# A change to a kernel

A Trainium2 kernel in raw Bass. Each change is traced through the code before it is run; then its result is given, and at the end why.

## The inputs

From the reference program:

~~~python
D_MODEL = 1024
BATCH = 1
SEQ = 256
DEPTH = 2
N_HEADS_ATTN = 8
HEAD_DIM = 64
N_KV_GROUPS = 2
HEADS_PER_GROUP = N_HEADS_ATTN // N_KV_GROUPS
D_ATTN = N_HEADS_ATTN * HEAD_DIM
D_KV = N_KV_GROUPS * HEAD_DIM
D_CONV = D_MODEL - D_ATTN
CONV_WIDTH = 3
CMP_BLOCK = 32
CMP_STRIDE = 16
CMP_OVERLAP = CMP_BLOCK // CMP_STRIDE
CMP_HIDDEN = 256
SEL_BLOCK = 64
SEL_RATIO = SEL_BLOCK // CMP_STRIDE
N_SELECT = 16
WINDOW = 512
Q_BLOCK = 128
ROPE_THETA = 500000.0
ROPE_DIM = HEAD_DIM // 4
D_FF = 2816
N_GATES = 3 * N_HEADS_ATTN
D_IN_PROJ = D_ATTN + 6 * D_KV + N_GATES + 3 * D_CONV
EPS = 1e-6
NEG_INF = -1e30
FORCE_SCORE = 1e9
MAX_POS_OFFSET = 1024
SCALE = 1.0 / math.sqrt(HEAD_DIM)
DEPTH_2 = 1
GRID_W = 64
CTX_LEN = 256
N_MOD = 6
F_GROUPS = 8
F_GROUP_DIM = 128
F_WIDTH = F_GROUPS * F_GROUP_DIM
D_INNER = 2 * D_MODEL
N_HEADS = D_INNER // HEAD_DIM
N_GROUPS = 4
HEADS_PER_GROUP_2 = N_HEADS // N_GROUPS
D_STATE = 128
BC_WIDTH = N_GROUPS * D_STATE
CONV_K = 5
CHUNK = 128
def setup_inputs(seed=0):
    out = dict(first_inputs(seed))
    for name, value in second_inputs(seed + 1).items():
        if name != "x":
            out[name + "_2"] = value
    return out
def setup_inputs(seed=0):
    import zlib
    import numpy as np
    out = dict(_drawn_inputs(seed))
    spreads = {}
    factors = {'cmp_pe_k': 8.0,
     'cmp_pe_v': 3.398,
     'ctx_2': 8.0,
     'c_ctx_2': 6.061,
     'b_mod_2': 3.707,
     'norm1_w_2': 7.136,
     'norm2_w_2': 3.548,
     'conv_b_2': 8.0,
     'd_skip_2': 64.0,
     'ssd_norm_w_2': 8.0,
     'b_router_2': 8.0,
     'b_gate_up_2': 8.0,
     'b_down_2': 42.027}
    for name, (base, spread) in spreads.items():
        noise = np.random.default_rng([zlib.crc32(name.encode()), seed]).standard_normal(out[name].shape)
        drawn = base * np.exp(spread * noise) if base else spread * noise
        out[name] = __import__('jax').numpy.asarray(drawn.astype(out[name].dtype))
    for name, factor in factors.items():
        out[name] = (out[name] * factor).astype(out[name].dtype)
    return out
~~~

## The kernel

This version passes the check below. Parts that the changes do not touch are left out, as marked.

~~~python
import numpy as np
import concourse.bass as bass
from concourse import mybir
F32 = mybir.dt.float32
F32R = mybir.dt.float32r
I32 = mybir.dt.int32
U32 = mybir.dt.uint32
ALU = mybir.AluOpType
ACT = mybir.ActivationFunctionType
AX = mybir.AxisListType
P = 128
SEQ = 256
MT = SEQ // P
D = 1024
KD = D // P
# ... lines 16 to 42 left out
N_EXP, TOP_K = 32, 4
N_MOD = 6
POOL_HALVES = (*range(2, 9), *range(16, 26))
SLOTS = 64
# ... lines 47 to 68 left out
    def up(self, name, *key):
        step = 16 if name.startswith("dma_") else 1
        sem = self.sem(name)
        count = self.n[SHARED.get(name, name)] = self.n[SHARED.get(name, name)] + step
        if key:
            assert (name, key) not in self.marks, (name, key)
            self.marks[name, key] = count
        return sem, step
    def at(self, name, *key, back=0):
        sem, n = self.sem(name), self.known.get((name, key), 1)
        return sem, self.value(name, n, back)
    def last(self, name):
        return self.sem(name), self.value(name, self.n[SHARED.get(name, name)], 0)
# ... lines 82 to 100 left out
def view(t, off, *dims):
    n = int(np.prod(dims))
    a = t[:, off:off + n]
    if len(dims) == 1:
        return a
    names = "abcd"[:len(dims)]
    return a.rearrange(f"p ({' '.join(names)}) -> p {' '.join(names)}", **dict(zip(names, dims)))
# ... lines 108 to 153 left out
    at, off = {}, 0
    for k, v in c.items():
        at[k] = (off, v.shape[1])
        off += v.shape[1]
    return at, np.concatenate([v.astype(np.float32) for v in c.values()], axis=1)
# ... lines 159 to 175 left out
        self.h, self.k, self.width, self.chunk, self.j, self.buf, self.after = h, k, width, chunk, j, buf, after
class Chunk:
    def __init__(self, c, src, kt, width, slot, before):
        self.c, self.src, self.kt, self.width, self.slot, self.before, self.halves = c, src, kt, width, slot, before, []
        self.j0 = 0
class Kernel:
# ... lines 182 to 191 left out
        self.bank = [nc.alloc_psum_tensor(f"bank{i}", [P, 512], F32) for i in range(8)]
# ... lines 193 to 199 left out
        self.work, self.work_r = self.both("work", WORK)
# ... lines 201 to 204 left out
        self.ident = self.const("ident")
# ... lines 206 to 210 left out
        at = self.nc.sbuf_base
# ... lines 212 to 282 left out
        sp, up = self.nc.sync, self.s.up
# ... lines 284 to 304 left out
    def part(self, half, ring):
        return ring[half.chunk.slot][:, half.j * HALF:half.j * HALF + half.k * half.width]
    def act_split(self, n=1):
        act, at, up = self.nc.scalar, self.s.at, self.s.up
        for half in self.halves[self.act_half:self.act_half + n]:
# ... lines 310 to 319 left out
        dve, at, up = self.nc.vector, self.s.at, self.s.up
        while self.dve_half in self.by_pool:
            self.dve_half += 1
        for half in self.halves[self.dve_half:self.dve_half + n]:
# ... lines 324 to 329 left out
        pool, at, up = self.nc.gpsimd, self.s.at, self.s.up
        half = self.halves[h]
# ... lines 332 to 335 left out
    def pe_take(self, wait=True):
        half = self.halves[self.pe_half]
# ... lines 338 to 355 left out
        pe, at, up = self.nc.tensor, self.s.at, self.s.up
# ... lines 357 to 372 left out
        pe, at, up = self.nc.tensor, self.s.at, self.s.up
# ... lines 374 to 395 left out
        pe, at, up = self.nc.tensor, self.s.at, self.s.up
# ... lines 397 to 412 left out
        self.mm = self.matmul3(self.bank[2 * m + h][:, :], actT, (slice(None), k_at, slice(m * P, (m + 1) * P)),
                               w, (slice(None), k, slice(h * 512, (h + 1) * 512)), k_at == k_first, k_at == k_last)
    def pe_last(self, actT, k0, st, part_ready, inside=None):
        pe, at, up = self.nc.tensor, self.s.at, self.s.up
# ... lines 417 to 441 left out
        act, at, up = self.nc.scalar, self.s.at, self.s.up
# ... lines 443 to 448 left out
        pool, at, up = self.nc.gpsimd, self.s.at, self.s.up
# ... lines 450 to 455 left out
        pool, at, up = self.nc.gpsimd, self.s.at, self.s.up
# ... lines 457 to 462 left out
        act, at, up = self.nc.scalar, self.s.at, self.s.up
# ... lines 464 to 467 left out
        dve, at, up = self.nc.vector, self.s.at, self.s.up
# ... lines 469 to 471 left out
    def pe_turn(self, st, src, kt, waits):
        pe, at, up = self.nc.tensor, self.s.at, self.s.up
        for w in waits:
            pe.wait_ge(*at(*w))
        for q in range(kt // 2):
# ... lines 477 to 479 left out
            for k in (0, 1):
                for m in range(MT):
                    tr = pe.transpose(self.bank[b][:, k * SEQ + m * P:k * SEQ + (m + 1) * P],
# ... lines 483 to 485 left out
        act, at, up = self.nc.scalar, self.s.at, self.s.up
# ... lines 487 to 498 left out
        dve, at, up = self.nc.vector, self.s.at, self.s.up
# ... lines 500 to 512 left out
    def pe_turn_x(self, st, m, h):
        pe, at, up = self.nc.tensor, self.s.at, self.s.up
        pe.wait_ge(*(at("x_new", self.turn_after[st], m, h) if self.turn_after[st] else at("dma_first", 0)))
        for k in range(4):
            tr = pe.transpose(self.bank[4 + 2 * m + h][:, k * P:(k + 1) * P],
# ... lines 518 to 520 left out
        act, at, up = self.nc.scalar, self.s.at, self.s.up
# ... lines 522 to 527 left out
        dve, at, up = self.nc.vector, self.s.at, self.s.up
# ... lines 529 to 536 left out
        act, at, up = self.nc.scalar, self.s.at, self.s.up
# ... lines 538 to 551 left out
        pool, at, up = self.nc.gpsimd, self.s.at, self.s.up
# ... lines 553 to 559 left out
        dve, at, up = self.nc.vector, self.s.at, self.s.up
# ... lines 561 to 592 left out
        at = self.layer * N_LAYER_COLS + LAYER_COLS[name][0]
# ... lines 594 to 602 left out
    def pe_ffn(self, st):
        pe, at, up = self.nc.tensor, self.s.at, self.s.up
# ... lines 605 to 608 left out
        def hidden_turned(i, width):
            pe.wait_ge(*at("hid", st, i, MT - 1))
            for j2 in range(0, width // P, 2):
# ... lines 612 to 615 left out
                for j in (0, 1):
                    for m in range(MT):
                        tr = pe.transpose(self.bank[b][:, j * SEQ + m * P:j * SEQ + (m + 1) * P],
# ... lines 619 to 641 left out
        act, at, up = self.nc.scalar, self.s.at, self.s.up
# ... lines 643 to 696 left out
        dve, at, up = self.nc.vector, self.s.at, self.s.up
# ... lines 698 to 752 left out
        self.before, self.gain, self.next = before, self.gain_of(pre), following
# ... lines 754 to 760 left out
        act, at, up = self.nc.scalar, self.s.at, self.s.up
# ... lines 762 to 768 left out
        for which in range(2):
# ... lines 770 to 773 left out
        dve, at, up, last = self.nc.vector, self.s.at, self.s.up, self.s.last
# ... lines 775 to 788 left out
        for which, quarter in ((0, 0.25), (1, 0.0)):
# ... lines 790 to 806 left out
        dve, up, last = self.nc.vector, self.s.up, self.s.last
# ... lines 808 to 816 left out
    def mixer_views(self):
        at = [0]
        def take(*dims):
            v = view(self.work, at[0], *dims)
            at[0] += int(np.prod(dims))
            return v
# ... lines 823 to 841 left out
        at[0] = scratch
# ... lines 843 to 852 left out
        pool, at, up = self.nc.gpsimd, self.s.at, self.s.up
# ... lines 854 to 874 left out
    def pe_turned(self, srcs, b, name, *key):
        for i, src in enumerate(srcs):
            for m in range(MT):
                tr = self.nc.tensor.transpose(self.bank[b][:, i * SEQ + m * P:i * SEQ + (m + 1) * P], src(m), self.ident)
        tr.then_inc(*self.s.up(name, *key))
    def pe_scores(self, st, i):
        pe, at, up, bank = self.nc.tensor, self.s.at, self.s.up, self.bank
# ... lines 882 to 897 left out
    def pe_turn_p(self, st, i):
        pe, at, up, bank = self.nc.tensor, self.s.at, self.s.up, self.bank
        b, m, g = self.units[i]
        pe.wait_ge(*at("p", st, i))
        for half in range(2):
# ... lines 903 to 906 left out
            for hh in (2 * half, 2 * half + 1):
                for kb in range(m + 1):
                    tr = pe.transpose(bank[4 + half][:, ((hh % 2) * 2 + kb) * P:((hh % 2) * 2 + kb + 1) * P],
# ... lines 910 to 912 left out
        pe, at, up = self.nc.tensor, self.s.at, self.s.up
# ... lines 914 to 924 left out
    def pe_mixer(self, st):
        pe, at, up, bank, ident = self.nc.tensor, self.s.at, self.s.up, self.bank, self.ident
# ... lines 927 to 981 left out
        pe, at, up = self.nc.tensor, self.s.at, self.s.up
# ... lines 983 to 985 left out
        for j, (half, w) in enumerate(self.bg_parts):
# ... lines 987 to 994 left out
    def pe_turn_part(self, st, src, b):
        pe, up = self.nc.tensor, self.s.up
        for q in range(2):
            for k in (0, 1):
                for m in range(MT):
                    tr = pe.transpose(self.bank[b + q][:, k * SEQ + m * P:k * SEQ + (m + 1) * P],
# ... lines 1001 to 1003 left out
        pe, at = self.nc.tensor, self.s.at
# ... lines 1005 to 1008 left out
    def pe_turn_o(self, st, m):
        pe, at, up = self.nc.tensor, self.s.at, self.s.up
# ... lines 1011 to 1014 left out
        for k in range(4):
            tr = pe.transpose(self.bank[6 + k // 2][:, k % 2 * SEQ + m * P:k % 2 * SEQ + (m + 1) * P],
# ... lines 1017 to 1019 left out
        pe, at, up = self.nc.tensor, self.s.at, self.s.up
        pe.wait_ge(*at("p", st, 7))
        pe.wait_ge(*at("turn_lo", (st, "u"), 1))
        half, w = self.pe_take()
# ... lines 1024 to 1032 left out
        pe, at, up, bank = self.nc.tensor, self.s.at, self.s.up, self.bank
# ... lines 1034 to 1044 left out
    def pe_compressed_turn(self, st):
        pe, at, up = self.nc.tensor, self.s.at, self.s.up
        pe.wait_ge(*at("cmp_hid", st))
        pe.wait_ge(*at("z", st, 5, 0))
        for hb in range(2):
            tr = pe.transpose(self.bank[7][:, hb * 64:(hb + 1) * 64], self.hid_c[0:64, hb * P:(hb + 1) * P],
# ... lines 1051 to 1053 left out
        pe, at, up, bank = self.nc.tensor, self.s.at, self.s.up, self.bank
# ... lines 1055 to 1064 left out
        pe, at, up, bank = self.nc.tensor, self.s.at, self.s.up, self.bank
# ... lines 1066 to 1075 left out
    def pe_compressed_p(self, st):
        pe, at, up = self.nc.tensor, self.s.at, self.s.up
        pe.wait_ge(*at("mod_copied", self.mod_at + 2))
        pe.wait_ge(*at("cmp_p", st))
        for m in range(MT):
            tr = pe.transpose(self.bank[7][:, m * P:(m + 1) * P], self.s_c[:, m].rearrange("p a b n -> p (a b n)"),
# ... lines 1082 to 1084 left out
        pe, at, up = self.nc.tensor, self.s.at, self.s.up
# ... lines 1086 to 1090 left out
        pe, at, up, bank = self.nc.tensor, self.s.at, self.s.up, self.bank
# ... lines 1092 to 1105 left out
        pe, at, up, bank = self.nc.tensor, self.s.at, self.s.up, self.bank
# ... lines 1107 to 1117 left out
        dve, at, up = self.nc.vector, self.s.at, self.s.up
# ... lines 1119 to 1124 left out
        dve, at, up = self.nc.vector, self.s.at, self.s.up
# ... lines 1126 to 1131 left out
    def act_exps(self, st, i):
        act, at, up = self.nc.scalar, self.s.at, self.s.up
# ... lines 1134 to 1139 left out
        for hh in range(4):
            e = act.activation(self.sc[i % 2][:, hh, 0:nk],
                               self.bank[2 * (i % 2) + hh % 2][:, (hh // 2) * SEQ:(hh // 2) * SEQ + nk], ACT.Exp,
                               bias=self.att[:, 24 + 4 * (i % 2) + 2 * (hh % 2) + hh // 2:25 + 4 * (i % 2) + 2 * (hh % 2) + hh // 2],
# ... lines 1144 to 1146 left out
        act, up = self.nc.scalar, self.s.up
# ... lines 1148 to 1150 left out
        act, at = self.nc.scalar, self.s.at
# ... lines 1152 to 1157 left out
        act, at, up = self.nc.scalar, self.s.at, self.s.up
# ... lines 1159 to 1163 left out
        act, at, up, bank = self.nc.scalar, self.s.at, self.s.up, self.bank
# ... lines 1165 to 1231 left out
        act, at, up = self.nc.scalar, self.s.at, self.s.up
# ... lines 1233 to 1237 left out
        act, at, up = self.nc.scalar, self.s.at, self.s.up
# ... lines 1239 to 1245 left out
        dve, at, up = self.nc.vector, self.s.at, self.s.up
# ... lines 1247 to 1253 left out
        dve, at, up = self.nc.vector, self.s.at, self.s.up
# ... lines 1255 to 1258 left out
        act, at, up = self.nc.scalar, self.s.at, self.s.up
# ... lines 1260 to 1268 left out
        dve, at, up = self.nc.vector, self.s.at, self.s.up
# ... lines 1270 to 1278 left out
        dve, at, up = self.nc.vector, self.s.at, self.s.up
# ... lines 1280 to 1287 left out
    def dve_values(self, st, i):
        dve, at, up, last = self.nc.vector, self.s.at, self.s.up, self.s.last
# ... lines 1290 to 1298 left out
        dve.tensor_tensor(out.rearrange("p (h d) -> p h d", d=DK), self.bank[6][:, :].rearrange("p (h d) -> p h d", d=DK),
                          coef.unsqueeze(2).broadcast_to([P, H, DK]), ALU.mult).then_inc(*up("att_o", st, pair))
# ... lines 1301 to 1307 left out
        dve, at, up = self.nc.vector, self.s.at, self.s.up
# ... lines 1309 to 1316 left out
        dve, at, up, last, bank = self.nc.vector, self.s.at, self.s.up, self.s.last, self.bank
# ... lines 1318 to 1420 left out
    def dve_compressed_scores(self, st):
# ... lines 1422 to 1435 left out
        dve.tensor_tensor(s3, s3, smax.unsqueeze(2).broadcast_to([P, 16, NCP]), ALU.subtract).then_inc(*up("cmp_sub", st))
    def dve_compressed_p(self, st):
# ... lines 1438 to 1452 left out
        dve.tensor_tensor(s3, s3, coef.unsqueeze(2).broadcast_to([P, 16, NCP]), ALU.mult).then_inc(*up("cmp_p", st))
# ... lines 1454 to 1480 left out
    def second_views(self):
        def w(off, *dims):
            return view(self.work, off, *dims)
        def wr(off, *dims):
            return view(self.work_r, off, *dims)
# ... lines 1486 to 1530 left out
        self.uT = [wr(3072 + j * 2048, KD, SEQ) for j in range(2)]
        self.yT = [wr(7168, 2 * KD, SEQ), wr(14336, 2 * KD, SEQ)]
        self.mix = w(18432, MT, D)
        self.mixT = self.uT
        self.ob = w(14336, MT, D)
        self.blocks = [("Bc", d, j, 16 + 4 * d + j) for d in range(2) for j in range(4)]
        self.blocks += [("Xc", g, j, 4 * g + j) for g in range(NG2) for j in range(4)]
# ... lines 1538 to 1543 stand in the diff
        for u in range(16):
            n = 1 if u % 2 else 2
            self.pieces.append(range(p, p + n))
            p += n
        assert p == 24
# ... lines 1549 to 1554 left out
    def act_context_norm(self):
# ... lines 1556 to 1558 left out
        self.act_rstd("ctx", self.ctx, D, 2)
# ... lines 1560 to 1573 left out
    def pe_turn_whole(self, st, src, waits):
# ... lines 1575 to 1577 left out
        for q in range(KD // 2):
            for k in (0, 1):
                for m in range(MT):
                    tr = pe.transpose(self.bank[4 + q][:, k * SEQ + m * P:k * SEQ + (m + 1) * P],
                                      src[:, m, (2 * q + k) * P:(2 * q + k + 1) * P], self.ident)
            tr.then_inc(*up("turned", st, q))
    def act_turn_even(self, st, gain, shift, dst):
        act, at, up = self.nc.scalar, self.s.at, self.s.up
        for q in (0, 2):
            act.wait_ge(*at("turned", st, q))
            for j in (0, 1):
                k = 2 * q + j
                act.activation(dst[:, k, :], self.bank[4 + q][:, j * SEQ:(j + 1) * SEQ], ACT.Identity,
                               scale=gain[:, k:k + 1], bias=shift[:, k:k + 1]).then_inc(*up("turn_even", st, k))
# ... lines 1592 to 1608 left out
    def act_context_hi(self):
# ... lines 1610 to 1612 left out
        act.copy(self.cx[0], self.src[0]).then_inc(*up("cx_hi", 0))
# ... lines 1614 to 1618 left out
    def dve_context_lo(self):
# ... lines 1620 to 1622 left out
        dve.tensor_tensor(self.cx[1], self.src[0], self.cx[0].bitcast(F32), ALU.subtract).then_inc(*up("cx_lo", 0))
# ... lines 1624 to 1653 left out
    def pe_conv_turn(self, n):
# ... lines 1655 to 1659 left out
        for t in range(1 if kind == "B" else MT):
            src = self.BT[a][:, j, a * P:(a + 1) * P] if kind == "B" else self.acc[n % 3][:, t * P:(t + 1) * P]
            tr = pe.transpose(self.bank[2 + n % 2][:, t * P:(t + 1) * P], src, self.ident)
        tr.then_inc(*up("conv_turned", n))
    def act_conv_first(self, n):
# ... lines 1665 to 1669 left out
        act.activation(self.acc[n % 3], self.conv_bank(n)[:, 0:SEQ], ACT.Identity, scale=wt[:, 2:3],
                       bias=wt[:, 5:6]).then_inc(*up("tap_first", n))
# ... lines 1672 to 1677 left out
    def act_conv_turn(self, n):
# ... lines 1679 to 1683 left out
        if kind == "B":
            act.copy(self.B[:, a, cols], src[:, 0:P]).then_inc(*up("turn_out", n))
# ... lines 1686 to 1690 left out
        act.copy(dst, src[:, 0:SEQ].rearrange("p (t n) -> p t n", t=MT)).then_inc(*up("turn_out", n))
# ... lines 1692 to 1714 left out
    def pe_cumsum(self, s):
# ... lines 1716 to 1722 left out
        pe.matmul(bank[5][:, 128:256], self.con["ones"], flat(dA), start=True, stop=True).then_inc(*up("cumsum", s))
    def pe_acs_turned(self):
# ... lines 1725 to 1727 left out
        for m in range(MT):
            for part in range(2):
                rows = slice(64 * m + 32 * part, 64 * m + 32 * part + 32)
# ... lines 1731 to 1733 left out
    def act_acs_hi(self):
        act, at, up = self.nc.scalar, self.s.at, self.s.up
        act.wait_ge(*at("acs_turned", 0))
        act.copy(self.acs_T, self.bank[5][:, 0:2 * P].rearrange("p (d n) -> p d n", d=2)).then_inc(*up("acs_hi", 0))
    def dve_acs_lo(self):
        dve, at, up = self.nc.vector, self.s.at, self.s.up
        dve.wait_ge(*at("acs_hi", 0))
        for m in range(MT):
            rows = slice(64 * m + 32, 64 * m + 64)
            dve.tensor_tensor(self.acs_T[rows], self.bank[5][rows, 0:2 * P].rearrange("p (d n) -> p d n", d=2),
                              self.acs_T[rows].bitcast(F32), ALU.subtract).then_inc(*up("acs_lo", m))
    def dve_acs_wide(self, d):
# ... lines 1746 to 1749 left out
        dve.tensor_tensor(self.acs_wide[d], spread(self.acs_T[:, d].bitcast(F32), 1, 8),
                          self.con["head_of"].unsqueeze(2).broadcast_to([P, 8, P]), ALU.mult).then_inc(*up("acs_wide", d))
    def act_softplus(self, s):
# ... lines 1753 to 1761 left out
        act.activation(tmp, tmp, ACT.Ln, bias=1.0).then_inc(*up("softplus", s))
# ... lines 1763 to 1788 left out
    def dve_dt_ends(self, s):
# ... lines 1790 to 1797 left out
        dve.tensor_tensor(T["dX"], total, T["acs"], ALU.subtract).then_inc(*(up("dt", "ends", s) if s else up("dt")))
# ... lines 1799 to 1803 left out
    def dve_dt_last(self, s):
# ... lines 1805 to 1807 left out
        if s:
            dve.tensor_tensor(flat(T["nb"]), flat(T["nb"]), flat(T["acs"]), ALU.subtract).then_inc(*up("dt", "nb"))
# ... lines 1810 to 1827 left out
    def act_state_ctx(self, g):
        act, at, up = self.nc.scalar, self.s.at, self.s.up
        for d in range(2):
            act.wait_ge(*at("state_c", d, g))
            act.copy(self.h_st[d][:, g * 512:(g + 1) * 512], self.bank[6 + d][:, :]).then_inc(*up("h0", d, g))
# ... lines 1833 to 1903 left out
    def dve_projections(self):
        dve, at, up = self.nc.vector, self.s.at, self.s.up
        for n in range(56):
# ... lines 1907 to 1931 left out
            elif n == 15:
                dve.wait_ge(*at("hx_hi", 0))
                dve.wait_ge(*self.raw_at(self.dt_chunk[1]))
                dve.tensor_tensor(self.hx[1], self.src[1], self.hx[0].bitcast(F32), ALU.subtract).then_inc(*up("hx_lo", 0))
# ... lines 1936 to 1968 left out
    def pe_unit(self, u):
# ... lines 1970 to 1979 left out
        for half in range(2):
# ... lines 1981 to 1984 left out
            rows = slice(64 * m, 64 * m + 64)
            pe.matmul(bank[2 + half][:, :].rearrange("p (h l) -> p h l", h=4), self.group_r[rows, g:g + 1].broadcast_to([64, P]),
                      self.acs_wide[d][rows, 4 * half:4 * half + 4], start=False, stop=True).then_inc(*up("seg", u, half))
# ... lines 1988 to 2009 left out
    def act_unit(self, u):
# ... lines 2011 to 2016 left out
        act.copy(self.cbT[u % 2], bank[4][:, 0:P]).then_inc(*up("cbT", u))
        for half in range(2):
# ... lines 2019 to 2021 left out
            for hh in range(4):
                h = 8 * g + 4 * half + hh
                i = act.activation(self.dec[half][:, hh, :], bank[2 + half][:, hh * P:(hh + 1) * P], ACT.Exp,
                                   bias=nb[:, m, d, h:h + 1])
# ... lines 2026 to 2030 left out
        for p in self.pieces[u]:
            c, j, m = p // 4, p // 2 % 2, p % 2
            if j:
                act.wait_ge(*(at(*self.piece_done[c]) if m else at("z_mm", c)))
                dst = self.z[:, m, c * 512:(c + 1) * 512] if c < 4 else self.U[m][:, (c - 4) * 512:(c - 3) * 512]
                act.copy(dst, bank[m][:, :]).then_inc(*up("z_out", c, m))
# ... lines 2037 to 2080 left out
    def pe_dense(self):
# ... lines 2082 to 2097 left out
        for i, part in enumerate((2, 5)):
            for h in range(2):
# ... lines 2100 to 2103 left out
                mm.then_inc(*up("g_spread", part, h))
# ... lines 2105 to 2119 left out
        for m in range(MT):
            for h in range(2):
# ... lines 2122 to 2124 left out
                for k in range(4):
                    tr = pe.transpose(bank[4 + 2 * m + h][:, k * P:(k + 1) * P],
                                      self.mix[:, m, (4 * h + k) * P:(4 * h + k + 1) * P], self.ident)
                tr.then_inc(*up("mix_turned", m, h))
# ... lines 2129 to 2132 left out
    def pe_y_turned(self, qs):
        pe, at, up = self.nc.tensor, self.s.at, self.s.up
        for q in qs:
            pe.wait_ge(*(at("y_lo", q - 4) if q >= 4 else at("uT_lo", 4 + q)))
            for k in (0, 1):
                for m in range(MT):
                    tr = pe.transpose(self.bank[4 + q % 4][:, k * SEQ + m * P:k * SEQ + (m + 1) * P],
                                      self.y[:, m, (2 * q + k) * P:(2 * q + k + 1) * P], self.ident)
            tr.then_inc(*up("y_turned", q))
# ... lines 2142 to 2177 left out
    def act_dense(self):
# ... lines 2179 to 2190 left out
        for g in (1, 3, 5, 7):
            act.wait_ge(*at("four_t", g))
            act.copy(self.AB[:, g, :], bank[4 + g % 4][:, :]).then_inc(*up("AB_odd", g))
        self.act_split(2)
        for i, (part, dst) in enumerate(((2, self.g1), (5, self.g2))):
            for h in range(2):
                act.wait_ge(*at("g_spread", part, h))
                act.copy(dst[:, h * 512:(h + 1) * 512], bank[4 + 2 * i + h][:, :]).then_inc(*up("g_out", part, h))
        self.act_gate(2)
        self.act_split(1)
        for g in range(8):
            act.wait_ge(*at("four_d", g))
            act.copy(self.uT[0][:, g, :], bank[4 + g % 4][:, 0:SEQ]).then_inc(*up("uT_hi", g))
# ... lines 2204 to 2215 left out
        for m in range(MT):
            for h in range(2):
                act.wait_ge(*at("mix_turned", m, h))
                act.copy(self.mixT[0][:, 4 * h:4 * h + 4, m * P:(m + 1) * P],
                         bank[4 + 2 * m + h][:, :].rearrange("p (k n) -> p k n", k=4)).then_inc(*up("mix_hi", m, h))
# ... lines 2221 to 2226 stand in the diff
        for m in range(MT):
            dve.wait_ge(*at("z_silu", m))
            dve.wait_ge(*at("y", 15))
            dve.tensor_tensor(self.y[:, m, :], self.y[:, m, :], self.z[:, m, :], ALU.mult).then_inc(*up("z_mul", m))
# ... lines 2231 to 2236 left out
        for g in range(8):
            dve.wait_ge(*at("uT_hi", g))
            dve.tensor_tensor(self.uT[1][:, g, :], bank[4 + g % 4][:, 0:SEQ], self.uT[0][:, g, :].bitcast(F32),
                              ALU.subtract).then_inc(*up("uT_lo", g))
# ... lines 2241 to 2268 left out
        def turned_lo(m, h):
            dve.wait_ge(*at("mix_hi", m, h))
            to = (slice(None), slice(4 * h, 4 * h + 4), slice(m * P, (m + 1) * P))
            dve.tensor_tensor(self.mixT[1][to], bank[4 + 2 * m + h][:, :].rearrange("p (k n) -> p k n", k=4),
                              self.mixT[0][to].bitcast(F32), ALU.subtract).then_inc(*up("mix_lo", m, h))
# ... lines 2274 to 2276 left out
        turned_lo(0, 0)
        turned_lo(0, 1)
        mixed(1, 1)
        turned_lo(1, 0)
# ... lines 2281 to 2286 stand in the diff
                cols = slice(h * 512, (h + 1) * 512)
                dve.tensor_tensor(self.ob[:, m, cols], bank[2 * m + h][:, :], self.g1[:, cols],
                                  ALU.mult).then_inc(*up("o_gained", m, h))
            for h in range(2):
                cols = slice(h * 512, (h + 1) * 512)
# ... lines 2292 to 2330 left out
    def moe_views(self):
        at = [self.base]
        slot5 = WORK - CHUNK - 256
        def take(*dims):
            v = view(self.work, at[0], *dims)
            at[0] += int(np.prod(dims))
            assert at[0] <= slot5, at[0]
            return v
        self.slots = [*self.ring, self.split_f[:, 0:CHUNK], self.split_f[:, CHUNK:2 * CHUNK],
                      self.work[:, slot5:slot5 + CHUNK]]
# ... lines 2341 to 2349 stand in the diff
        self.end, self.WT, self.W4, self.by_group = take(MT, D), take(P), take(MT, TOP_K, N_EXP), take(SEQ)
        self.M, self.W, self.eq = take(MT, N_EXP), take(MT, N_EXP), take(MT, TOP_K, N_EXP)
        self.top, self.idx_f, self.ew = take(MT, 8), take(MT, 8), take(MT, 8)
        self.sums, self.over, self.logits = take(8), take(4), take(MT, N_EXP)
        self.idx_u = take(MT, 8).bitcast(U32)
        self.g2_rows = take(512)
    def bias_rows(self, m, h):
        return slice(64 * h + 32 * m, 64 * h + 32 * m + 32)
# ... lines 2358 to 2368 stand in the diff
        pool.memset(self.weight, 0.0).then_inc(*up("zeros", 0))
        for m in range(MT):
            self.pool_rstd_of("h2", 0, m)
    def pe_shift(self):
# ... lines 2373 to 2375 left out
        for k in range(KD):
            mm = pe.matmul(self.bank[4][:, 0:N_EXP], self.mod_T[:, 3, k, 0:1].broadcast_to([P, P]), w_r[:, k, :],
                           start=(k == 0), stop=(k == KD - 1))
        mm.then_inc(*up("shift_mm", 0))
    def dve_shift(self):
        dve, at, up = self.nc.vector, self.s.at, self.s.up
        dve.wait_ge(*at("shift_mm", 0))
        dve.tensor_tensor(self.shifted, self.bank[4][:, 0:N_EXP], self.col2["b_router"], ALU.add).then_inc(*up("shifted", 0))
# ... lines 2384 to 2386 left out
    def pe_router(self):
        pe, at, up, bank = self.nc.tensor, self.s.at, self.s.up, self.bank
        pe.wait_ge(*at("shifted", 0))
        for m in range(MT):
            for h in range(2):
                pe.wait_ge(*at("x_new", "second", m, h))
                for k in range(4):
                    tr = pe.transpose(bank[4 + 2 * m + h][:, k * P:(k + 1) * P],
                                      self.x[:, m, (4 * h + k) * P:(4 * h + k + 1) * P], self.ident)
                tr.then_inc(*up("turned", "h2", m, h))
# ... lines 2397 to 2407 left out
        for m in range(MT):
            mm = pe.matmul(bank[1][:, m * N_EXP:(m + 1) * N_EXP], self.by_group[:, m * P:(m + 1) * P],
                           self.con["row_of"][:, 0:N_EXP], start=True, stop=True)
        mm.then_inc(*up("logits", 0))
        for m in range(MT):
            for h in range(2):
                pe.matmul(bank[4 + 2 * m + h][:, :], self.ident, self.x[:, m, h * 512:(h + 1) * 512], start=True,
                          stop=False)
        pe.wait_ge(*at("route", "M"))
        con, M = self.con, self.M
        pe.matmul(bank[2][:, 0:64], con["before"], flat(M), start=True, stop=False)
        pe.matmul(bank[2][:, 32:64], con["ones"], M[:, 0, :], start=False, stop=True).then_inc(*up("counts", 0))
        pe.matmul(bank[3][:, 0:64], con["ones"], flat(M), start=True, stop=True).then_inc(*up("counts", 1))
    def pe_b_down(self):
        pe, at, up, bank = self.nc.tensor, self.s.at, self.s.up, self.bank
        pe.wait_ge(*at("route", "W"))
        for m in range(MT):
            for h in range(2):
# ... lines 2426 to 2433 stand in the diff
            act.wait_ge(*at("turned", "h2", 0, h))
            for k in range(4):
                i = act.activation(self.h2T[:, 4 * h + k, 0:P], bank[4 + h][:, k * P:(k + 1) * P], ACT.Identity,
                                   scale=self.gain2[:, 4 * h + k:4 * h + k + 1])
            i.then_inc(*up("turn_even", "h2", h))
        for m in range(MT):
# ... lines 2440 to 2442 left out
            act.activation(self.squares, self.x[:, m, :], ACT.Square, scale=D ** -0.5,
# ... lines 2444 to 2452 left out
    def act_b_down(self):
        act, at, up = self.nc.scalar, self.s.at, self.s.up
        act.wait_ge(*at("W_turned", 0))
        act.copy(self.WT, self.bank[2][:, 0:P]).then_inc(*up("WT", 0))
    def dve_router(self):
# ... lines 2458 to 2484 left out
        dve.tensor_tensor(eq, experts, spread(idx_f[:, :, 0:TOP_K], 3, N_EXP), ALU.is_equal).then_inc(*up("route"))
# ... lines 2486 to 2491 left out
        dve.wait_ge(*at("zeros", 0))
# ... lines 2493 to 2498 left out
        dve.tensor_tensor(self.W4, eq, spread(ew[:, :, 0:TOP_K], 3, N_EXP), ALU.mult).then_inc(*up("route"))
# ... lines 2500 to 2507 left out
        dve.tensor_scalar(weight[:, :, 0:N_EXP], W, 1.0 / 1.702, None, ALU.mult).then_inc(*up("route"))
# ... lines 2509 to 2516 left out
    def dve_rounds(self):
        dve, up, last = self.nc.vector, self.s.up, self.s.last
        for r in range(1, ROUNDS):
            cols = slice(r * N_EXP, (r + 1) * N_EXP)
            dve.tensor_scalar(self.rank[:, :, cols], self.rank[:, :, 0:N_EXP], -float(r * SLOTS), None,
                              ALU.add).then_inc(*up("route"))
            dve.tensor_copy(self.weight[:, :, cols], self.weight[:, :, 0:N_EXP]).then_inc(*up("route"))
        dve.wait_ge(*last("route"))
    def sp_expert(self, first, key):
        sp, t = self.nc.sync, self.t
        at, up = self.s.at, self.s.up
        for q in range(6):
# ... lines 2529 to 2537 stand in the diff
            if k % 4 == 3:
                mm.then_inc(*up("gathered", key, k // 4))
    def act_gather(self, key):
        act, at, up = self.nc.scalar, self.s.at, self.s.up
        act.wait_ge(*at("gathered", key, 0))
        for k in range(4):
            i = act.activation(self.xg[:, k, :], self.bank[0][:, k * SLOTS:(k + 1) * SLOTS], ACT.Identity,
                               scale=self.gain2[:, k:k + 1], bias=self.mod_T[:, 3, k, 0:1])
        i.then_inc(*up("xg_left", key))
    def dve_gather(self, key):
        dve, at, up = self.nc.vector, self.s.at, self.s.up
        dve.wait_ge(*at("gathered", key, 1))
        for k in range(4, KD):
            i = dve.tensor_scalar(self.xg[:, k, :], self.bank[1][:, k * SLOTS:(k + 1) * SLOTS], self.gain2[:, k:k + 1],
                                  self.mod_T[:, 3, k, 0:1], ALU.mult, ALU.add)
        i.then_inc(*up("xg_right", key))
    def dve_choose(self, column, key):
        for m in range(MT):
            i = self.nc.vector.tensor_scalar(self.Pm[:, m, :], self.con["slot"][:, 1:SLOTS + 1], self.rank[:, m, column], None,
                                             ALU.is_equal)
        i.then_inc(*self.s.up("Pm", key))
    def dve_weigh(self, e, column, key):
        dve, up = self.nc.vector, self.s.up
        slot2 = spread(self.con["slot"][:, 1:SLOTS + 1], 1, 2)
# ... lines 2562 to 2569 stand in the diff
                rows = slice(h * SLOTS, (h + 1) * SLOTS)
                mm = self.nc.tensor.matmul(self.bank[4 + 2 * m + h][:, :], self.PT[rows, m * P:(m + 1) * P],
                                           self.yb[rows, :], start=False, stop=stop)
        mm.then_inc(*self.s.up(name, 0))
    def pe_pair(self, q, bank, lhsT, k0, start, stop):
        self.nc.tensor.wait_ge(*self.s.at(f"dma_w{q}", "next", back=1))
        w = self.slots[q].rearrange("p (k n) -> p k n", k=4)
        for k in range(4):
            for h in range(2):
                mm = self.nc.tensor.matmul(self.bank[bank][h * SLOTS:(h + 1) * SLOTS, :], lhsT(k0 + k),
                                           w[:, k, h * 512:(h + 1) * 512], start=start and k == 0, stop=stop and k == 3)
        mm.then_inc(*self.s.up(f"w_used{q}", 0))
    def pe_expert(self):
        pe, at, up, bank = self.nc.tensor, self.s.at, self.s.up, self.bank
        pe.wait_ge(*at("xg_left", "next", back=1))
        pe.wait_ge(*at("xg_right", "next", back=1))
        for part in range(2):
            for c in range(2):
# ... lines 2588 to 2609 stand in the diff
            self.pe_pair(4 + c, 2, lambda k: self.aT[:, k % 4, k // 4, :], 4 * c, c == 0, c == 1)
    def act_expert(self):
        act, at, up, bank = self.nc.scalar, self.s.at, self.s.up, self.bank
        act.wait_ge(*at("gate_min", 0))
        act.activation(self.silu, self.gate, ACT.Silu, scale=1.702).then_inc(*up("swish", 0))
        act.wait_ge(*at("PW_turned", 0))
        act.copy(self.PT, bank[2][:, 0:MT * P]).then_inc(*up("PT", 0))
        act.wait_ge(*at("a_turned", 0))
        act.copy(self.aT.rearrange("p a b c -> p (a b c)"), bank[3][:, :]).then_inc(*up("aT", 0))
        self.act_gather("next")
    def dve_expert(self, e, column):
        dve, at, up, bank = self.nc.vector, self.s.at, self.s.up, self.bank
        self.dve_choose(bass.ds(column + 1, 1), "next")
        dve.wait_ge(*at("gate_up", 0))
        dve.tensor_scalar(self.gate, bank[0][:, :], 7.0, None, ALU.min).then_inc(*up("gate_min", 0))
        dve.wait_ge(*at("gate_up", 1))
        dve.tensor_scalar(self.a, bank[1][:, :], 7.0, -7.0, ALU.min, ALU.max).then_inc(*up("up_clip", 0))
        dve.wait_ge(*at("up_clip", 0))
        dve.wait_ge(*at("swish", 0))
        dve.scalar_tensor_tensor(self.a, self.a, 1.0, self.silu, ALU.add, ALU.mult).then_inc(*up("a", 0))
        dve.wait_ge(*at("PW_turned", 0))
# ... lines 2631 to 2633 left out
        dve.tensor_tensor(self.yb, bank[2][:, :], self.g2_rows, ALU.mult).then_inc(*up("yb", 0))
    def dve_expert_gain(self):
        dve, at, up = self.nc.vector, self.s.at, self.s.up
        dve.wait_ge(*at("g_out", 5, 1))
        for h in range(2):
            rows = slice(h * SLOTS, (h + 1) * SLOTS)
# ... lines 2640 to 2643 left out
        dve.tensor_tensor(self.b_down, self.b_down, self.g2_rows, ALU.mult).then_inc(*up("b_gained", 0))
    def before_experts(self):
        pe, act, dve = self.nc.tensor, self.nc.scalar, self.nc.vector
        at, lead = self.s.at, self.s.lead
        pe.wait_ge(*at("Pm", "first"))
# ... lines 2649 to 2658 left out
        self.nc.scalar.wait_ge(*at("zeros", 0))
        act.sem_inc(*lead("yb", 1))
        act.sem_inc(*lead("PT", 1))
# ... lines 2662 to 2698 left out
    def pe_end(self):
# ... lines 2700 to 2702 left out
        for m in range(MT):
            for h in range(2):
                rows = self.bias_rows(m, h)
                pe.matmul(self.bank[4 + 2 * m + h][:, :], self.WT[rows, :], self.b_down[rows, :], start=False, stop=False)
        pe.wait_ge(*after("yb", (0,), turns))
        pe.wait_ge(*after("PT", (0,), turns))
        for m in range(MT):
            for h in range(2):
                rows = slice(h * SLOTS, (h + 1) * SLOTS)
# ... lines 2712 to 2918 left out
~~~

## The check

Each version is built for the chip and then run in the instruction-level simulator with its race detector on. The run must end, and the outputs must be finite and agree with the reference within bounds. A version can fail by a data race, a semaphore race, a deadlock, NaN or inf, wrong values, a read of memory that it has not written, or a refusal by the build. The simulator fills memory that was never written with NaN and refuses most reads of bytes that still belong to an earlier tile.

## Change 1, to the kernel above

~~~diff
--- before.py
+++ after.py
@@ -1538,6 +1538,7 @@
         self.blocks += [(k, d, j, b + 4 * d + j) for d in range(2) for k, b in (("B", 16), ("C", 24)) for j in range(4)]
         self.blocks += [("X", g, j, 4 * g + j) for g in range(NG2) for j in range(4)]
         self.shifted = w(13632, N_EXP)
+        self.bias, self.bias_r = w(7168, 2, 512), wr(8192, 2, 512)
         self.w_of_none = wr(at + P, SEQ)
         self.units = [(d, m, g) for g in range(NG2) for d, m in ((0, 0), (1, 1), (0, 1), (1, 0))]
         self.pieces, p = [], 0
@@ -2221,6 +2222,7 @@
             if m == 0:
                 self.act_split(1)
         self.act_split(2)
+        self.act_bias()
     def dve_dense(self):
         dve, at, up, last, bank = self.nc.vector, self.s.at, self.s.up, self.s.last, self.bank
         self.dve_split(1)
@@ -2281,6 +2283,7 @@
         turned_lo(1, 1)
         self.dve_shift()
         self.dve_split(3)
+        self.dve_bias()
         for m in range(MT):
             dve.wait_ge(*(at(*self.o_done) if m else at("first_tile", "w_o")))
             for h in range(2):
@@ -2341,9 +2344,13 @@
         self.h2T = view(self.xf, 0, KD, SEQ)
         ew = ROUNDS * N_EXP + 1
         self.xs, self.squares, self.gate, self.silu = take(MT, D), take(D), take(512), take(512)
-        self.bias, self.b_down = take(2 * D), take(512)
+        assert at[0] == 7168
+        at[0] += 2 * D
+        self.b_down = take(512)
         self.xg, self.a, self.aT, self.yb = take(KD, SLOTS), take(512), take(4, 2, SLOTS), take(512)
-        self.Pm, self.PW, self.PT, self.sel = take(MT, SLOTS), take(MT, 2 * SLOTS), take(MT * P), take(SLOTS)
+        self.Pm, self.PW, self.PT = take(MT, SLOTS), take(MT, 2 * SLOTS), take(MT * P)
+        self.col_half, self.sel = take(2 * SLOTS), view(self.work_r, at[0], 2 * SLOTS)
+        at[0] += 2 * SLOTS
         self.rank, self.weight = take(MT, ew), take(MT, ew)
         assert at[0] <= 13632
         at[0] = 14336
@@ -2358,11 +2365,21 @@
     def pool_router(self):
         pool, at, up, t = self.nc.gpsimd, self.s.at, self.s.up, self.t
         pool.wait_ge(*at("mix_turned", 1, 1))
+        gate_up = t["b_gate_up"].rearrange("e (a h n) -> e a h n", a=2, h=2)
+        for h in range(2):
+            for part in range(2):
+                rows = slice(64 * h + 32 * part, 64 * h + 32 * part + 32)
+                pool.dma_start(self.bias[rows], gate_up[:, :, h]).then_inc(*up("dma_bias", h, part))
         for m in range(MT):
             for h in range(2):
                 pool.dma_start(self.b_down[self.bias_rows(m, h), :], t["b_down"][:, h * 512:(h + 1) * 512]).then_inc(
                     *up("dma_b_down", m, h))
-        pool.dma_start(self.bias[0:N_EXP, :], t["b_gate_up"]).then_inc(*up("dma_bias", 0))
+        pool.memset(self.col_half, 0.0).then_inc(*up("zeros"))
+        pool.wait_ge(*self.s.last("zeros"))
+        for h in range(2):
+            rows = slice(h * SLOTS, (h + 1) * SLOTS)
+            pool.memset(self.col_half[rows, rows], 1.0).then_inc(*up("zeros", "half", h))
+        pool.wait_ge(*at("zeros", "half", 1))
         pool.memset(self.yb, 0.0).then_inc(*up("zeros"))
         pool.memset(self.PT, 0.0).then_inc(*up("zeros"))
         pool.memset(self.rank, -1000.0).then_inc(*up("zeros"))
@@ -2426,8 +2443,22 @@
                 tr = pe.matmul(bank[2][self.bias_rows(m, h), 0:P], self.W[:, m, :], self.ident, start=True, stop=True)
         tr.then_inc(*up("W_turned", 0))
         pe.wait_ge(*at("WT", 0))
-        pe.wait_ge(*at("dma_bias", 0))
+        pe.wait_ge(*at("bias_lo", 1))
         pe.wait_ge(*at("zeros", 0))
+    def act_bias(self):
+        act, at, up = self.nc.scalar, self.s.at, self.s.up
+        act.wait_ge(*at("dma_bias", 0, 0))
+        act.wait_ge(*at("dma_bias", 0, 1))
+        act.wait_ge(*at("dma_bias", 1, 0))
+        act.wait_ge(*at("dma_bias", 1, 1))
+        act.copy(self.bias_r, self.bias).then_inc(*up("bias_hi", 0))
+    def dve_bias(self):
+        dve, at, up = self.nc.vector, self.s.at, self.s.up
+        dve.wait_ge(*at("bias_hi", 0))
+        for h in range(2):
+            rows = slice(64 * h + 32, 64 * h + 64)
+            dve.tensor_tensor(self.bias_r[rows], self.bias[rows], self.bias_r[rows].bitcast(F32),
+                              ALU.subtract).then_inc(*up("bias_lo", h))
     def act_router(self):
         act, at, up, last, bank = self.nc.scalar, self.s.at, self.s.up, self.s.last, self.bank
         for h in range(2):
@@ -2529,9 +2560,9 @@
             if key == "next":
                 sp.wait_ge(*at(f"w_used{q}", 0))
             sp.dma_start(self.slots[q], t["stream3"][first + q]).then_inc(*up(f"dma_w{q}", key))
-    def pe_gather(self, key):
+    def pe_gather(self, key, ks=range(KD)):
         pe, up, bank = self.nc.tensor, self.s.up, self.bank
-        for k in range(KD):
+        for k in ks:
             for m in range(MT):
                 mm = pe.matmul(bank[k // 4][:, k * SLOTS:(k + 1) * SLOTS], self.xs[:, m, k * P:(k + 1) * P], self.Pm[:, m, :],
                                start=(m == 0), stop=(m == MT - 1))
@@ -2562,8 +2593,7 @@
         for m in range(MT):
             dve.tensor_scalar(self.PW[:, m, :].rearrange("p (a b) -> p a b", a=2), slot2, self.rank[:, m, column],
                               self.weight[:, m, column], ALU.is_equal, ALU.mult)
-        dve.tensor_copy(self.sel[0:N_EXP, :], self.con["row_of"][0:N_EXP, e].broadcast_to([N_EXP, SLOTS])).then_inc(
-            *up("PW", key))
+        dve.tensor_scalar(self.sel, self.col_half, self.con["row_of"][:, e], None, ALU.mult).then_inc(*up("PW", key))
     def pe_scatter(self, name, stop):
         for m in range(MT):
             for h in range(2):
@@ -2588,22 +2618,24 @@
                 self.pe_pair(2 * part + c, part, lambda k: self.xg[:, k, :], 4 * c, c == 0, False)
             if part == 0:
                 pe.wait_ge(*at("PW", "next", back=1))
-            for h in range(2):
-                mm = pe.matmul(bank[part][h * SLOTS:(h + 1) * SLOTS, :], self.sel[0:N_EXP, :],
-                               self.bias[0:N_EXP, part * D + h * 512:part * D + (h + 1) * 512], start=False, stop=True)
-            mm.then_inc(*up("gate_up", part))
-        pe.wait_ge(*at("yb", 0, back=1))
-        pe.wait_ge(*at("PT", 0, back=1))
-        self.pe_scatter("scattered", False)
-        for m in range(MT):
-            tr = pe.transpose(bank[2][:, m * P:(m + 1) * P], self.PW[:, m, :], self.ident)
-        tr.then_inc(*up("PW_turned", 0))
+            pe.matmul(bank[part][:, :], self.sel, self.bias_r[:, part], start=False, stop=True).then_inc(*up("gate_up", part))
+            if part == 0:
+                pe.wait_ge(*at("yb", 0, back=1))
+                pe.wait_ge(*at("PT", 0, back=1))
+                self.pe_scatter("scattered", False)
+                for m in range(MT):
+                    tr = pe.transpose(bank[2][:, m * P:(m + 1) * P], self.PW[:, m, :], self.ident)
+                tr.then_inc(*up("PW_turned", 0))
+        pe.wait_ge(*at("Pm", "next"))
+        pe.wait_ge(*at("gate_min", 0))
+        self.pe_gather("next", range(0, 4))
+        pe.wait_ge(*at("up_clip", 0))
+        self.pe_gather("next", range(4, 6))
         pe.wait_ge(*at("a", 0))
         for j in range(4):
             tr = pe.transpose(bank[3][:, j * P:(j + 1) * P], self.a[:, j * P:(j + 1) * P], self.ident)
         tr.then_inc(*up("a_turned", 0))
-        pe.wait_ge(*at("Pm", "next"))
-        self.pe_gather("next")
+        self.pe_gather("next", range(6, KD))
         pe.wait_ge(*at("aT", 0))
         pe.wait_ge(*at("PT", 0))
         for c in range(2):
~~~

### Trace

1. Hunks in order.
 - `second_views`: `self.bias` = work 7168..8192, `self.bias_r` = work_r 8192..9216.
 - `act_dense` ends with `act_bias()`; `dve_dense` gains `dve_bias()` after `dve_split(3)`.
 - `moe_views`: 2*D columns skipped from 7168; `sel` becomes [128, 128] F32R; `col_half` [128, 128] is new; rank and weight move.
 - `pool_router`: four bias DMAs on `dma_bias`, three memsets for `col_half` on `zeros`.
 - `pe_b_down` waits `bias_lo`; `act_bias` and `dve_bias` are new.
 - `pe_gather` takes `ks`; `dve_weigh` writes `sel` by `tensor_scalar`.
 - `pe_expert`: one bias matmul per part; scatter and PW transposes (banks 4-7, 2) move between parts; gather (banks 0, 1) is split around the `a` transposes (bank 3), with new waits on `gate_min` and `up_clip`.

2. Layout. `assert at[0] == 7168` after xs 2048, squares 1024, gate 512, silu 512 implies base 3072. Bias ends 9216, b_down 9728, xg 10240, a 10752, aT 11264, yb 11776, Pm 11904, PW 12160, PT 12416, col_half 12544, sel 12672. The tuple is evaluated left to right, so `take(2 * SLOTS)` advances `at[0]` before the `view` of sel. rank and weight add 4*ew; `assert at[0] <= 13632` holds for ew up to 240. With ROUNDS 4 (256 tokens by 64 slots; its definition is left out) ew is 129 and the end is 13188. `shifted` at 13632 is untouched.

3. Does the wider bias overwrite live data? `self.yT` holds 7168..11264 in its first half. Those bytes are read by PE matmuls before mix is formed. Pool waits `at("mix_turned", 1, 1)`, an increment on a later PE transpose, and the Trainium skill's TensorE page says matmuls complete in program order. `b_down` already lands on all four row groups of 9216..9728 under the same wait. ACT writes 8192..9216 only after the DMAs, which are behind that wait too. Ordered.

4. The DMAs: `gate_up[:, :, h]` is [32, 2, 512], destination `bias[rows]` [32, 2, 512], rows 0, 32, 64, 96. Old column `part*D + h*512 + n` equals index (a, h, n). All 128 partitions are filled, hi and lo rows holding the same values.
 Can the shared semaphore be met wrongly? It counts 16, 32, 48, 64 with four DMAs in flight. The DMA page warns that an intermediate value says nothing about which transfer landed, so waits at 16, 32, 48 prove little. ACT does not read until the wait at 64, which needs every increment. Data is safe. Whether a checker objects to the intermediate waits depends on how it treats one Pool queue; `dma_b_down` is incremented in the same pattern, but its waits are left out. A residual doubt remains.

5. Split and operands. `act.copy(self.bias_r, self.bias)` rounds to F32R. `dve_bias` on rows 32..64 and 96..128 forms bias minus hi in place; both SBUF inputs start in the same quadrant. It waits `bias_hi`, and ACT had waited for all DMAs. PE waits `bias_lo` 1, the second DVE increment, which covers everything earlier. Rows 64h hold hi, rows 64h+32 hold lo.

6. Deadlock in the dense tail? ACT's `act_bias` needs Pool's DMAs, which need `mix_turned` 1,1. Behind that are DVE's `mixed(...)` and PE work; the DVE's `turned_lo(1, 1)` precedes `dve_bias`. ACT's own `mix_hi` copies precede `act_bias`, as does its `act_split(2)`; DVE's `dve_split(3)` precedes `dve_bias`. The printed waits show no step needing something behind the two new calls. Pool's work before `pool_router` is left out.

7. `col_half`: memset zero, Pool waits `last("zeros")`, then ones at [0:64, 0:64] and [64:128, 64:128], then a wait. The first wait orders the ones after the zeros. DVE waits `zeros` 0 in `dve_router` before any weighing.

8. `sel` = col_half * row_of[:, e]. Are row_of rows 32..127 an identity repeated each 32 rows? The router uses `row_of[:, 0:N_EXP]` against `by_group` over all 128 partitions to give 32 logits, consistent with p mod 32; its definition is left out. Then output row c in half h sums rows 64h+e and 64h+32+e: hi + lo of the right 512 columns. That equals the two removed matmuls. 1.0 and 0.0 are exact in F32R. Output is 512 columns of one bank. `pe_pair` starts each 64-row half, separate quadrants, and the final full-height matmul with `start=False` adds in all of them.

9. Is `sel` overwritten too soon? `PW_turned` now fires before part 1's bias matmul, which reads `sel`, and DVE's weighing follows a wait on `PW_turned`. That looks exposed. But DVE earlier executes `dve.wait_ge(*at("gate_up", 1))`, and that increment is on part 1's bias matmul itself. DVE is FIFO, so the write comes after the read.

10. Bank 2 and PT. PE waits `yb` and `PT` back=1 before the scatter and PW transposes, so the prior DVE read of bank 2 is over. ACT's new PT copy follows `PW_turned`, after the scatter in PE order. The pairs into bank 2 still wait `PT` 0. yb's next write reads bank 2's pairs, later in PE order than the scatter; the exact wait there is left out but unchanged.

11. Gather. k 0..3 writes bank 0 after `gate_min`, DVE's only read of it. k 4, 5 write bank 1 after `up_clip`; k 6, 7 follow. Increments fire at k=3 and k=7 only, so `gathered` 0 and 1 each appear once. Each k closes its group before the next start, so clearing the bank's bits harms nothing. ACT reads bank 0 after `gathered` 0, and PE rewrites bank 0 only next turn after `xg_left`, `xg_right`. xg's readers, pairs 0..3, precede the gather. The previous turn's Pm reads end before `gathered` 1, on which `dve_gather` waits.

12. Cycle in the turn? gate_up 0 → gate_min → silu; gate_up 1 → up_clip → a → a_turned → aT. PE's wait on `gate_min` needs gate_up 0 already issued; `up_clip` needs gate_up 1 already issued; `a` needs swish, which needs no later PE work. ACT takes PT before aT, both available. First turn: `lead` raises yb and PT. No cycle.

13. The riskiest new access is the part 1 read of `sel` after `PW_turned`; `at("gate_up", 1)` closes it. Remaining doubts are unseen: row_of's lower rows, the semaphore helper for two more names and a second waiter, and the intermediate `dma_bias` waits. No printed line leads to a failure, so a pass is forecast.

Verdict before the run: it passes the check (chance of passing: 80 in 100).

### Result

The version failed with a semaphore race.

~~~text
SemaphoreRace: Activation (I-13059) waits for semaphore $165 dma_bias >= 16, which can be met by Pool (I-14047) (incremented it to 16) and also by Pool (I-14050) (incremented it to 64): on hardware the wait may pass after either.
~~~

## Trying a fix

Step 4 names the fault and leaves it as a doubt: the first of the four waits in `act_bias` is the Activation wait for `dma_bias` >= 16. Likely Pool's I-14047 is the first bias DMA and I-14050 the fourth; nothing orders their completions. Only a wait for all 64 is sound.

~~~diff
--- before.py
+++ after.py
@@ -2448,7 +2448,4 @@
     def act_bias(self):
         act, at, up = self.nc.scalar, self.s.at, self.s.up
-        act.wait_ge(*at("dma_bias", 0, 0))
-        act.wait_ge(*at("dma_bias", 0, 1))
-        act.wait_ge(*at("dma_bias", 1, 0))
         act.wait_ge(*at("dma_bias", 1, 1))
         act.copy(self.bias_r, self.bias).then_inc(*up("bias_hi", 0))
~~~

The remaining wait asks for 64, the sum of all four increments, so no DMA is left uncounted and any order of completion is harmless. `act.copy` still follows every bias byte, and `dve_bias` follows through `bias_hi`. No count or space changes. The risk is a second fault hidden by the first: the unseen rows of `row_of`, or the moved waits and `sel` in the expert loop. Chance of passing: 84 in 100.

The patched version passed the check.

The run confirms that the rest of the change passes once the three lower waits are gone; the patched version was not run on a chip. The patch removes the fault that the check reports: no wait that different DMAs can meet is left on `dma_bias`. ACT waited for 64 before the copy in the failing version too, so on a chip the patched program does the same with the data, and what changes is that the check is quiet. ACT still copies only after 64, so the order of the data is as before and no overlap or part of the change is given up. No other printed wait needs the same repair.

## Why change 1 failed

The deciding rule is the DMA page's: two DMAs in flight that share a semaphore can fill each other's counts. With only DMAs in flight on one semaphore, an increment that a wait does not count is safe only if it is ordered after the wait or after the increments counted. Before the change a single DMA raised `dma_bias`, so its wait counted the only increment.

A chip would not be harmed by this fault. In the failing version ACT also waits for 64 before `act.copy(self.bias_r, self.bias)` and does nothing with the data between the waits, so no early read follows.

The trace in hindsight. Step 4 went wrong. It had the mechanism in hand: "It counts 16, 32, 48, 64 with four DMAs in flight", and "waits at 16, 32, 48 prove little". It then settled only whether the data was safe and left the rest as "A residual doubt remains". The check lists a semaphore race as a failure of its own, beside a data race. The step made the checker's objection depend on one Pool queue, which does not order the completions of its DMAs, and cited `dma_b_down` although that semaphore's waits are not printed.

Step 13 repeated the point as an unseen doubt, though both the `dma_start` line with `up("dma_bias", h, part)`, which the loops issue four times, and the four waits are printed. Its "No printed line leads to a failure" was therefore false. The first run stopped at this race; the patched version leaves the rest of the change as it was and passed, so the check found no fault in what the other steps closed.

To carry over. When a change puts several DMAs in flight on one semaphore, check every wait on it: a wait below the full total is a semaphore race in this check unless each increment that it leaves out is ordered after the wait or after the increments that it counts. A later wait for the total protects the data but does not remove the race.
